# A change to a kernel

A Trainium2 kernel in raw Bass. Each change is traced through the code before it is run; then its result is given, and at the end why.

## The inputs

From the reference program:

~~~python
D_MODEL = 1024
BATCH = 1
SEQ = 128
DEPTH = 2
DEC_BATCH = 1
DEC_SEQ = 512
PAST_LEN = 128
GRID_W = 64
Q_BLOCK = 128
EPS = 1e-6
ROPE_THETA = 10000.0
N_MLA = (DEPTH + 1) // 2
N_GQA = DEPTH // 2
MLA_HEADS = 16
MLA_NOPE = 64
MLA_ROPE = 32
MLA_V = 64
Q_LORA = 384
KV_LORA = 256
KV_DIM = KV_LORA + MLA_ROPE
MLA_SCALE = 1.0 / math.sqrt(MLA_NOPE + MLA_ROPE)
GQA_HEADS = 16
GQA_KV_HEADS = 4
GQA_GROUP = GQA_HEADS // GQA_KV_HEADS
GQA_HEAD_DIM = 64
GQA_SCALE = 1.0 / math.sqrt(GQA_HEAD_DIM)
N_GROUPS = 4
EXPERTS_PER_GROUP = 4
N_EXPERTS = N_GROUPS * EXPERTS_PER_GROUP
TOP_K = 2
EXPERT_FF = 256
kernel_name = "hybrid_mla_gqa_hmoe_diffusion_step"
_drawn_inputs = setup_inputs
def setup_inputs(seed: int = 0) -> dict:
    key = jax.random.key(seed)
    ks = iter(jax.random.split(key, 40))
    f32 = jnp.float32
    D = D_MODEL
    def nrm(shape, scale):
        return scale * jax.random.normal(next(ks), shape, f32)
    def gain(shape):
        return 1.0 + 0.05 * jax.random.normal(next(ks), shape, f32)
    return {
        "x_prompt": nrm((BATCH, SEQ, D), 1.0),
        "x_sample": nrm((DEC_BATCH, DEC_SEQ, D), 1.0),
        "cache_mla": nrm((DEC_BATCH, N_MLA, PAST_LEN, KV_DIM), 1.0),
        "cache_gqa": nrm((DEC_BATCH, N_GQA, PAST_LEN, 2, GQA_KV_HEADS, GQA_HEAD_DIM), 1.0),
        "c": nrm((DEC_BATCH, D), 1.0),
        "c_ctx": nrm((D,), 1.0),
        "ada_w": nrm((DEPTH, D, 6 * D), 0.5 * D ** -0.5),
        "ada_b": nrm((DEPTH, 6 * D), 0.01),
        "norm_mix": gain((DEPTH, D)),
        "norm_ffn": gain((DEPTH, D)),
        "mla_w_dq": nrm((N_MLA, D, Q_LORA), D ** -0.5),
        "mla_q_norm": gain((N_MLA, Q_LORA)),
        "mla_w_uq": nrm((N_MLA, Q_LORA, MLA_HEADS * (MLA_NOPE + MLA_ROPE)), Q_LORA ** -0.5),
        "mla_w_dkv": nrm((N_MLA, D, KV_DIM), D ** -0.5),
        "mla_kv_norm": gain((N_MLA, KV_LORA)),
        "mla_w_uk": nrm((N_MLA, KV_LORA, MLA_HEADS, MLA_NOPE), KV_LORA ** -0.5),
        "mla_w_uv": nrm((N_MLA, KV_LORA, MLA_HEADS, MLA_V), KV_LORA ** -0.5),
        "mla_w_o": nrm((N_MLA, MLA_HEADS * MLA_V, D), (MLA_HEADS * MLA_V) ** -0.5),
        "gqa_w_qkv": nrm((N_GQA, D, (GQA_HEADS + 2 * GQA_KV_HEADS) * GQA_HEAD_DIM), D ** -0.5),
        "gqa_q_norm": gain((N_GQA, GQA_HEAD_DIM)),
        "gqa_k_norm": gain((N_GQA, GQA_HEAD_DIM)),
        "gqa_w_o": nrm((N_GQA, GQA_HEADS * GQA_HEAD_DIM, D), (GQA_HEADS * GQA_HEAD_DIM) ** -0.5),
        "moe_w_group": nrm((DEPTH, D, N_GROUPS), D ** -0.5),
        "moe_b_group": nrm((DEPTH, N_GROUPS), 0.01),
        "moe_w_expert": nrm((DEPTH, D, N_EXPERTS), D ** -0.5),
        "moe_b_expert": nrm((DEPTH, N_EXPERTS), 0.01),
        "moe_w_gate": nrm((DEPTH, N_EXPERTS, D, EXPERT_FF), D ** -0.5),
        "moe_w_up": nrm((DEPTH, N_EXPERTS, D, EXPERT_FF), D ** -0.5),
        "moe_w_down": nrm((DEPTH, N_EXPERTS, EXPERT_FF, D), EXPERT_FF ** -0.5),
        "final_norm": gain((D,)),
    }
def setup_inputs(seed=0):
    import zlib
    import numpy as np
    out = dict(_drawn_inputs(seed))
    spreads = {}
    factors = {'cache_mla': 4.451,
     'cache_gqa': 5.08,
     'ada_b': 3.662,
     'mla_q_norm': 8.0,
     'gqa_q_norm': 8.0,
     'moe_b_group': 5.744,
     'moe_b_expert': 8.0}
    for name, (base, spread) in spreads.items():
        noise = np.random.default_rng([zlib.crc32(name.encode()), seed]).standard_normal(out[name].shape)
        drawn = base * np.exp(spread * noise) if base else spread * noise
        out[name] = __import__('jax').numpy.asarray(drawn.astype(out[name].dtype))
    for name, factor in factors.items():
        out[name] = (out[name] * factor).astype(out[name].dtype)
    return out
~~~

## The kernel

This version passes the check below. Parts that the changes do not touch are left out, as marked.

~~~python
from contextlib import ExitStack
import numpy as np
import concourse.bass as bass
from concourse import mybir
F32 = mybir.dt.float32
I32 = mybir.dt.int32
ALU = mybir.AluOpType
ACT = mybir.ActivationFunctionType
AX = mybir.AxisListType
ds = bass.ds
P = 128
D = 1024
KD = D // P
NTILE = 5
# ... lines 15 to 19 left out
HEADS = 16
PAIR = HEADS // 2
# ... lines 22 to 26 left out
NG, EPG = 4, 4
NE = NG * EPG
NR = NG + NE
# ... lines 30 to 43 left out
STEPS = PAIR * PER_PAIR
# ... lines 45 to 48 left out
ADA_G = 4
ADA_Q = P // ADA_G
AW = 384
ADA_START = 6
ADA_ITEMS = [(0, a, min(AW, 2 * D - a)) for a in range(0, 2 * D, AW)] + [(0, a, min(AW, 6 * D - a)) for a in range(2 * D, 6 * D, AW)]
ADA_0 = len(ADA_ITEMS)
ADA_ITEMS += [(1, a, AW) for a in range(0, 6 * D, AW)]
ADA_ALL = len(ADA_ITEMS)
ADA_OFF = [D * sum(w for _, _, w in ADA_ITEMS[:j]) for j in range(ADA_ALL + 1)]
ADA_PART = {(0, 1): ADA_0, (1, 0): ADA_0 + 6, (1, 1): ADA_ALL}
ADA_FROM = (ADA_START, 8, 10, 12, 15, ADA_0)
ADA_SLOT = (0, 1, 2, 3, 5, 6, 4, 0, 1, 2, 3, 4, 0, 1, 2, 0, 1)
PART_ROWS = ((0, 2 * KD), (2 * KD, 6 * KD))
KCH, QCH = KEYS // 2, TOK // 2
MAKES = ("k", "k", "q", "q", "q", "q")
# ... lines 64 to 86 left out
C_EB = C_SEL + NR
# ... lines 88 to 98 left out
def bmid(ap, n):
    return ap.unsqueeze(1).broadcast_to([ap.shape[0], n, ap.shape[1]])
def blast(ap, n):
    return ap.unsqueeze(2).broadcast_to([ap.shape[0], ap.shape[1], n])
def split(ap, a):
    return ap.rearrange("p (a b) -> p a b", a=a)
# ... lines 105 to 117 left out
RWC = 32
def program(nc, ctx, A, O):
# ... lines 120 to 124 left out
    def S(name, layer=None):
        key = name if layer is None else f"{name}_{layer}"
        if key not in sems:
            sems[key] = ctx.enter_context(nc.semaphore(key))
        return sems[key]
# ... lines 130 to 134 left out
    modt = sb("modt", P)
    mod_vec = sb("mod_vec", 2 * P + 1)
    qkn_row = sb("qkn_row", 2 * HD)
    rbias, rw = sb("rbias", 2 * NR), sb("rw", KD * RWC)
# ... lines 139 to 150 left out
    modraw = [nc.dram_tensor(f"mod_raw{l}", (ADA_G, 2, 6 * D), F32).ap() for l in range(2)]
    modrow = [nc.dram_tensor(f"mod_rows{l}", (2, 6, D), F32).ap() for l in range(2)]
# ... lines 153 to 190 left out
    oT = (ar(21120, PAIR * TOK), ar(21504, PAIR * TOK))
    mod_raw = (ar(26624, AW), ar(26624 + AW, AW))
    modg, zeros = ar(27392, ADA_G * P), ar(25216, D)
    vecb = modg[:, 0:P]
    e_h, e_hT, e_junk, e_r, e_row = ar(0, NTILE * D), ar(6144, 2 * D), ar(8192, D), ar(9216, 1024), ar(11776, 4 * D)
# ... lines 196 to 224 left out
        half, at = divmod(it - 1, 2)
        return split(W_PT[half][h % 2], NB)[:, :, at * P:(at + 1) * P]
    PV0 = PAIR * NTILE
    CTX, HALF = 1, (2, 3)
    def wide_done(m, part):
        return PV0 + 3 * m + part
    def scores(s, keys):
        at = (s % 2) * 2 * BANK
# ... lines 233 to 245 left out
        at = m * TOK + it * P
        return oT[l][:, at:at + n * P]
    def ada_bank(j):
        return bank(6 + j % 2 if j < ADA_0 else 7, ADA_ITEMS[j][2])
    def ada_slot_of(j):
        return ADA_SLOT[j] if j < ADA_0 else (j - ADA_0) % 2
# ... lines 252 to 258 left out
    def ada_in(l, m):
        return [ADA_0 + 2 * m, ADA_0 + 2 * m + 1] if l == 0 else []
    def ada_between(t):
        return range(ADA_FROM[t], ADA_FROM[t + 1])
    def raw_stored(b, n):
        return 32 * sum(j % 2 == b for j in range(ADA_START, n))
# ... lines 265 to 298 left out
    first_inputs = [(vecb[0:VB_END], A["vec_b"]), (const[:, 0:C_ONE], A["const"][:, 0:C_ONE])]
    inputs = [(m_key[:, 0:KV], A["cache_mla"][0, 0]),
              (kvn_row, A["mla_kv_norm"][0:1, :].broadcast_to([P, KVL]))]
    late_inputs = [(const[:, C_ONE:], A["const"][:, C_ONE:]),
                   (qkn_row[:, 0:HD], A["gqa_q_norm"][0:1, :].broadcast_to([P, HD])),
                   (qkn_row[:, HD:2 * HD], A["gqa_k_norm"][0:1, :].broadcast_to([P, HD]))]
    for l in range(2):
        late_inputs.append((rbias[:, l * NR + NE:(l + 1) * NR], A["moe_b_group"][l:l + 1, :].broadcast_to([P, NG])))
        late_inputs.append((rbias[:, l * NR:l * NR + NE], A["moe_b_expert"][l:l + 1, :].broadcast_to([P, NE])))
    block = ctx.enter_context(nc.Block())
    @block.sync
    def _(sp):
        def load(sem, dst, src, kk):
            n = src.shape[1]
            half = (kk + 1) // 2 * (n // kk)
            sp.dma_start(dst[:, 0:half], src[:, 0:half]).then_inc(sem, 16)
            sp.dma_start(dst[:, half:n], src[:, half:n]).then_inc(sem, 16)
        def load_ada(j):
            if ada_freed(j):
                sp.wait_ge(S("ada_made"), ada_freed(j))
            src = A["ada_w"][ADA_OFF[j]:ADA_OFF[j + 1]].rearrange("(p n) -> p n", p=P)
            load(ada_landed(j)[0], ada_at(j), src, KD)
        def in_pieces(sem, dst, src):
            for a in range(0, dst.shape[1], PIECE):
                sp.dma_start(dst[:, a:a + PIECE], src[:, a:a + PIECE]).then_inc(sem, 16)
        def load_gu(l, e):
            in_pieces(landed(("gu", l, e)), slot_of(("gu", l, e)), A["moe_gu"][l, e])
        def load_dn(l, e):
# ... lines 327 to 335 stand in the diff
            load_dn(l, 0)
# ... lines 337 to 342 stand in the diff
                sp.wait_ge(S("gu_done", l), end)
                load_gu(l, e + RING_N)
                if e:
                    end = end_of(e - 1)
                    sp.wait_ge(S("y_done", l), end)
                    load_dn(l, e + RING_N - 1)
            end = end_of(NE - RING_N - 1)
            sp.wait_ge(S("y_done", l), end)
            load_dn(l, NE - 1)
            sp.wait_ge(S("h_ready"), NTILE * (l + 1))
            for v in range(2):
                sp.dma_start(gate_m[:, v * D:(v + 1) * D], modrow[l][v, 5:6, :].broadcast_to([P, D])).then_inc(S("gates_m"), 16)
            if l == 0:
                sp.dma_start(g_V[:, 0:NK], A["cache_gqa"][0, 0, :, 1].rearrange("t h d -> t (h d)")).then_inc(S("cache_landed"), 16)
                sp.dma_start(g_cache, A["cache_gqa"][0, 0, :, 0].rearrange("t h d -> t (h d)")).then_inc(S("cache_landed"), 16)
        def load_x(t):
            sp.dma_start(xt(t), A["x_sample"][0, (t - 1) * P:t * P, :]).then_inc(S(f"x_landed{t}"), 16)
        for j in range(ADA_START):
            load_ada(j)
        load_x(1)
        load(S("dq_landed"), w_dq, A["mla_w_dq"], KD)
        load(S("dkv_landed"), w_dkv, A["mla_w_dkv"], KD)
        for t in range(2, NTILE):
            load_ada(ADA_START + t - 2)
            load_x(t)
        load(S("ukv_landed"), w_uk, A["mla_w_uk"], 2)
        load(S("ukv_landed"), w_uv, A["mla_w_uv"], 2)
        for j in range(ADA_START + 3, ADA_0):
            load_ada(j)
        sp.wait_ge(S("ada_made"), 1 + max(j for j in range(ADA_0) if ada_slot_of(j) in (3, 4)))
        load(S("uq_landed"), w_uq, A["mla_w_uq"], 3)
        sp.wait_ge(S("ada_made"), ADA_0 - 2)
# ... lines 375 to 382 stand in the diff
            name = (f"qkv{b}", 1, 0)
            if b == 1:
                sp.wait_ge(gathered(0, 1), gathers(0, 0))
            if b < 2:
                end = end_of(NE - RING_N + b)
                sp.wait_ge(S("gu_done", 0), end)
# ... lines 389 to 394 stand in the diff
        experts(1)
        for t in range(NTILE):
            sp.wait_ge(S("y_ready"), t + 1)
            dst = O[0][0] if t == 0 else O[1][0, (t - 1) * P:t * P, :]
            sp.dma_start(dst, y_rows[:, t * D:(t + 1) * D]).then_inc(S("results_stored"), 16)
# ... lines 400 to 412 stand in the diff
            pool.dma_start(slots[a:b, :].rearrange("(p r) n -> p r n", r=n), bmid(zeros, n)).then_inc(S("table_zeroed"), 16)
        pool.wait_ge(S("table_zeroed"), 16 * ZEROINGS)
        for l in range(2):
            for t in range(NTILE):
                pool.wait_ge(S("slotted"), NTILE * l + t + 1)
                for c in range(2):
                    pool.indirect_dma_start(
                        slots, bass.IndirectOffsetOnAxis(ap=slot_i[:, 2 * t + c:2 * t + c + 1], axis=0),
                        e_h[:, t * D:(t + 1) * D], None).then_inc(S("rows_scattered"), 16)
            pool.wait_ge(S("rows_scattered"), 32 * NTILE * l + 16 * 2 * NTILE)
            wait_landed(pool, ("gu", l, FED))
            pool.nop().then_inc(S("gu_ready"), 1)
            for e in range(FED, NE):
                if FED < e < NE - 1:
                    wait_landed(pool, ("gu", l, e + 1))
                    pool.nop().then_inc(S("gu_ready"), 1)
                wait_landed(pool, ("dn", l, e))
                pool.nop().then_inc(S("dn_ready"), 1)
                if e == FED:
                    wait_landed(pool, ("gu", l, e + 1))
                    pool.nop().then_inc(S("gu_ready"), 1)
            pool.wait_ge(S("last_stored"), 16 * (RING_N + 1) * (l + 1))
            for t in range(NTILE):
                for c in range(2):
                    pool.indirect_dma_start(
                        e_g[t][:, c * D:(c + 1) * D], None, slots,
                        bass.IndirectOffsetOnAxis(ap=slot_i[:, 2 * t + c:2 * t + c + 1], axis=0))\
                        .then_inc(gathered(t, c), 16)
    @block.scalar
    def _(act):
        for dst, src in first_inputs:
            act.dma_start(dst, src).then_inc(S("first_inputs"), 16)
        act.dma_start(xt(0), A["x_prompt"][0]).then_inc(S("x_landed0"), 16)
# ... lines 446 to 456 left out
        def mod_out(j):
            act.wait_ge(S("ada_made"), j + 1)
            if 2 <= j < ADA_START + 2:
                act.wait_ge(S("mod_summed"), j - 1)
            if j >= ADA_START + 2:
                act.wait_ge(S(f"mod_raw_out{j % 2}"), raw_stored(j % 2, j))
            l, at, w = ADA_ITEMS[j]
            raw = mod_raw[j % 2][:, 0:w]
            act.activation(raw, ada_bank(j), ACT.Copy).then_inc(S("ada_out"), 1)
            if j >= ADA_START:
                act.wait_ge(S("ada_out"), j + 1)
                for v in range(2):
                    act.dma_start(modraw[l][:, v, at:at + w], raw[v::ADA_Q]).then_inc(S(f"mod_raw_out{j % 2}"), 16)
        def mod_fetch(l, part):
            for b in range(2):
                act.wait_ge(S(f"mod_raw_out{b}"), raw_stored(b, ADA_PART[l, part]))
            n = 2 * l + part - 1
            if n:
                act.wait_ge(S("mod_ready"), n)
            a, b = PART_ROWS[part]
            k = b - a
            for v in range(2):
                act.dma_start(split(modg[v * k:(v + 1) * k], ADA_G),
# ... lines 480 to 491 stand in the diff
            if t == 0:
                act.wait_ge(S("weighted"), l + 1)
            act.wait_ge(gathered(t, 0), gathers(l, t) if t else 16 * (l + 1))
            a = e_g[t][:, 0:D]
            act.activation(a, a, ACT.Copy, scale=w_pair[:, t:t + 1]).then_inc(S("scaled"), 1)
        def heads(l, hook):
            g = l * STEPS
            for s in range(STEPS + 2):
                if s >= 2:
                    j = s - 2
                    keys = step(j)[3]
                    act.wait_ge(S("p_turned"), g + j + 1)
                    m, it = step(j)[0:2]
                    if l == 0 and j >= 4:
                        act.wait_ge(S("pv_done"), (j - 4) // 2 + 1)
                    if l and m:
                        act.wait_ge(S("pv_done"), wide_done(m - 1, HALF[(it - 1) // 2] if it else CTX))
                    turned = ps[:, 4 * BANK:4 * BANK + keys]
                    act.activation(pt_out(l, j), split(turned, NB) if l and it else turned, ACT.Copy).then_inc(S("pt_ready"), 1)
                if s < STEPS:
                    keys = step(s)[3]
                    act.wait_ge(S("max_ready"), g + s + 1)
                    b = s % HEADS
                    act.activation(split(pbuf(l, s, keys), 2 if keys > P else 1), scores(s, keys), ACT.Exp, bias=hst[:, b:b + 1],
                                   accum_out=hsum[:, b:b + 1]).then_inc(S("exp_ready"), 1)
                    hook(l, *divmod(s, PER_PAIR))
        def key_out(m, c):
            act.wait_ge(S("made"), len(MAKES) * m + c + 1)
            at = (2 * m % 4) * KEYS + c * KCH
            act.activation(m_kT[0:NOPE, at:at + KCH], bank(7, KCH)[0:NOPE], ACT.Copy).then_inc(S("made_even"), 1)
        def hook(l, m, r):
            if l and m == 0 and r in Q_OUT_AT[0]:
                i = Q_OUT_AT[0].index(r)
                act.wait_ge(S("turned", 1), NKEYT + 1)
                out, in_ = last_query(i, 0)
                act.activation(out, in_, ACT.Copy, scale=SCALE[1]).then_inc(S("last_queries"), 1)
            if l == 0 and m + 1 < PAIR and r < 2:
                key_out(m + 1, r)
# ... lines 530 to 550 stand in the diff
                    act.wait_ge(S("logits_part"), NTILE * l + t - 1)
                hT = e_hT[:, (t % 2) * D:(t % 2 + 1) * D]
                if t == LAT:
                    act.wait_ge(S("half_turned"), l + 1)
                    act.activation(hT[:, 0:BANK], bank(0), ACT.Copy).then_inc(S("half_hT"), 1)
                    act.wait_ge(S("h_turned"), NTILE * l + t + 1)
                    act.activation(hT[:, BANK:D], bank(1), ACT.Copy).then_inc(S("hT_out"), 1)
                else:
                    act.wait_ge(S("h_turned"), NTILE * l + t + 1)
                    act.activation(hT, ps[:, 0:D], ACT.Copy).then_inc(S("hT_out"), 1)
            def parts_out(t):
# ... lines 562 to 567 stand in the diff
                mod_fetch(1, 0)
            for t in range(NTILE + 2):
                if 2 <= t:
                    parts_out(t - 2)
                if 1 <= t <= NTILE:
                    hT_out(t - 1)
                if t < LAT:
                    act.wait_ge(S("mix_out"), NTILE * l + t + 1)
                    square(t, e_junk)
                if t == LAT:
                    act.wait_ge(S("half_out"), l + 1)
                    act.activation(e_junk[:, 0:BANK], xt(LAT)[:, 0:BANK], ACT.Square, accum_out=ssq_half[:])
                    act.wait_ge(S("mix_out"), NTILE * (l + 1))
                    act.activation(e_junk[:, BANK:D], xt(LAT)[:, BANK:D], ACT.Square, accum_out=ssq[:, LAT:NTILE]).then_inc(S("squared"), 1)
                    act.drain()
                if t < NTILE:
                    root(f"ffn{l}", t, t + 1, t)
            act.wait_ge(S("shifted"), l + 1)
            act.activation(r_ex, r_sh, ACT.Exp).then_inc(S("r_exp"), 1)
            act.activation(table_of[:], ones[:, 0:1], ACT.Silu)
            def sil(t, u):
# ... lines 589 to 723 left out
        for t in range(LAT):
# ... lines 725 to 730 left out
            if t:
                act.wait_ge(S("qk_ready"), t)
# ... lines 733 to 736 left out
            if t == 0:
                act.wait_ge(S("qk_ready"), 1)
# ... lines 739 to 761 left out
        act.dma_start(norm_row, A["final_norm"].unsqueeze(0).broadcast_to([P, D])).then_inc(S("final_landed"), 16)
# ... lines 763 to 773 left out
    def _(dve):
# ... lines 775 to 779 left out
        def modulation(l, part):
            n = 2 * l + part
            rows = 2 * (PART_ROWS[part][1] - PART_ROWS[part][0])
            dve.wait_ge(S("mod_landed"), 64 * n)
            if n == 2:
                dve.wait_ge(S("mod_stored"), 32)
            m = modt[0:rows, :]
            nc.vector.tensor_reduce(m, modg[0:rows].rearrange("p (g n) -> p n g", g=ADA_G), AX.X, ALU.add)
            settle()
            nc.vector.tensor_tensor(m, m, mod_vec[0:rows, 0:P], ALU.add)
            settle()
            nc.vector.scalar_tensor_tensor(m, m, mod_vec[0:rows, 2 * P:2 * P + 1], mod_vec[0:rows, P:2 * P],
                                           ALU.add, ALU.mult).then_inc(S("mod_ready"), 1)
            if part == 0:
                dve.wait_ge(S("mod_turned"), 1)
                nc.vector.tensor_copy(modc[:, MODC * l:MODC * (l + 1)], bank(4 - l, MODC))
                settle()
# ... lines 797 to 845 left out
        def heads(l, hook):
# ... lines 847 to 863 left out
            if l == 0:
                latent_out(PAIR - 1)
            else:
                prompt_out(1, PAIR - 1)
                half_out(PAIR - 1, 0)
                half_out(PAIR - 1, 1)
        def key_out(m, c):
            dve.wait_ge(S("made"), len(MAKES) * m + c + 1)
            at = ((2 * m + 1) % 4) * KEYS + c * KCH
            nc.vector.tensor_copy(m_kT[0:NOPE, at:at + KCH], bank(7, KCH)[NOPE:P]).then_inc(S("made_out"), 1)
        def query_out(m, i):
            dve.wait_ge(S("made"), len(MAKES) * m + 3 + i)
# ... lines 876 to 879 left out
        def hook(l, m, r):
            if l == 0 and m + 1 < PAIR and r in MAKE_AT:
# ... lines 882 to 886 left out
            if l == 0 and m and r == 4:
                if m == PAIR - 1:
                    dve.wait_ge(S("table_zeroed"), 16 * ZEROINGS)
                latent_out(m - 1)
            if l == 0 and r == PROMPT_AT + 1:
                prompt_out(l, m)
            if l and m:
                if r == CTX_OUT - PER_PAIR:
                    prompt_out(l, m - 1)
                for half in range(2):
                    if r == HALF_OUT[half] - PER_PAIR:
                        half_out(m - 1, half)
            if l and m == 0 and r in Q_ROPE_AT:
                i = Q_ROPE_AT.index(r)
                if i < 2:
                    times(LAT, i, 0, HEADS)
                else:
                    settle()
                    rope_g(LAT, 0, HEADS)
            if l and m == 0 and r in Q_OUT_AT[1]:
                i = Q_OUT_AT[1].index(r)
# ... lines 908 to 915 stand in the diff
            if t == 1:
                dve.wait_ge(S("late_inputs"), 16 * len(late_inputs))
            dve.wait_ge(S("proj_squared", 0), t + 1)
            nc.vector.tensor_scalar(pst[:, 2:3], pst[:, 0:1], 1.0 / QL, EPS, ALU.mult, ALU.add)
            nc.vector.tensor_scalar(pst[:, 3:4], pst[:, 1:2], 1.0 / KVL, EPS, ALU.mult, ALU.add).then_inc(S("proj_mean"), 1)
            dve.wait_ge(S("proj_root"), t + 1)
            nc.vector.reciprocal(pst[:, 6:8], pst[:, 4:6])
            settle()
            if t >= 2:
                dve.wait_ge(S("turned", 0), t)
            j = t if t > 0 else 5
            key = m_key[:, j * KV:(j + 1) * KV]
            nc.vector.tensor_scalar(m_ql[:, (t % 2) * QL:(t % 2 + 1) * QL], bank(2, QL), pst[:, 6:7], None, ALU.mult)
            nc.vector.scalar_tensor_tensor(key[:, 0:KVL], bank(3, KVL), pst[:, 7:8], kvn_row, ALU.mult, ALU.mult)
            pe_ = bank(3, ROPE, KVL)
            if t == 0:
                nc.vector.tensor_copy(key[:, KVL:KV], pe_).then_inc(S("proj_out", 0), 1)
            else:
                cs, sn = m_rope[:, 0:ROPE], m_rope[:, ROPE:2 * ROPE]
                at = (t - 1) * ROPE
# ... lines 936 to 963 left out
        def rope_g(t, a, b):
            n = (b - a) * HD // 2
            out = split(qk_cols(t, a, b), n)
            rope(out[..., 0], out[..., 1], split(qk_work(t, 0, a, b), n), split(qk_work(t, 1, a, b), n)).then_inc(S("qk_ready"), 1)
            settle()
        def post_g(t):
# ... lines 970 to 978 left out
            if t == 0:
                q, k = qk_cols(0, 0, HEADS), qk_cols(0, HEADS, ALL_HEADS)
                nc.vector.tensor_tensor(split(q, HEADS), split(q, HEADS), bmid(qkn_row[:, 0:HD], HEADS), ALU.mult)
                nc.vector.tensor_tensor(split(k, KVH), split(k, KVH), bmid(qkn_row[:, HD:2 * HD], KVH), ALU.mult).then_inc(S("qk_ready"), 1)
# ... lines 983 to 1024 left out
        T_LG, T_SC, T_M, T_MX, T_O = (R_FREE + k for k in (0, NR, 2 * NR, 2 * NR + G5, 2 * NR + 2 * G5))
        T_E2 = T_O + NR
# ... lines 1027 to 1040 left out
        def pick(l, t):
            lg, o, m = rt(T_LG, NR), rt(T_O, NR), rt(T_M, G5)
            dve.wait_ge(S("logits"), NTILE * l + t + 1)
            op(nc.vector.tensor_tensor(lg, bank(2, NR, P), rbias[:, l * NR:(l + 1) * NR], ALU.add)).then_inc(S("logits_in"), 1)
            first_max(o, lg, m, rt(T_MX, G5), rt(T_SC, NR), G5)
            op(nc.vector.scalar_tensor_tensor(rt(T_E2, NE), o[:, 0:NE], MASKED, lg[:, 0:NE], ALU.mult, ALU.add))
            first_max(rt(T_O2, NE), rt(T_E2, NE), rt(T_M2, NG), rt(T_MX2, NG), rt(T_SC, NE), NG)
            og, m12 = o[:, NE:NR], rt(T_M12, 2 * NE)
# ... lines 1049 to 1057 left out
            nc.vector.tensor_scalar(rt(R_SH + t * NG, NG), lg[:, NE:NR], m[:, NG:G5], None, ALU.subtract)
# ... lines 1059 to 1134 left out
        def experts(l):
            dve.wait_ge(S("gates_a"), 32 * l + 16 * 2)
            dve.wait_ge(S("rows_e"), 64 * l + 16 * 4)
            if l == 0:
                modulation(1, 0)
            for t in range(LAT):
# ... lines 1141 to 1146 left out
                nc.vector.tensor_tensor(h, xt(t), e_row[:, 2 * v * D:(2 * v + 1) * D], ALU.mult)
# ... lines 1148 to 1151 left out
                nc.vector.scalar_tensor_tensor(h, h, rstd[:, t:t + 1], e_row[:, (2 * v + 1) * D:(2 * v + 2) * D],
# ... lines 1153 to 1155 left out
            for half in range(2):
# ... lines 1157 to 1162 left out
                nc.vector.tensor_tensor(h[:, c], x[:, c], e_row[:, 2 * D:3 * D][:, c], ALU.mult)
# ... lines 1164 to 1169 left out
            for half in range(2):
                c = slice(half * BANK, (half + 1) * BANK)
                nc.vector.scalar_tensor_tensor(h[:, c], h[:, c], rstd[:, LAT:NTILE], e_row[:, 3 * D:4 * D][:, c],
# ... lines 1173 to 1185 left out
                nc.vector.transpose(e_xsT[:, c].rearrange("p (k r b) -> p k r b", k=KD, b=XB),
                                    e_xs[:, c].rearrange("p (r a k) -> p k r a", k=KD, a=XB)).then_inc(S("xsT_ready", l), 1)
            def hid(t, u):
                dve.wait_ge(S("sil_ready", l), t + 1)
                c = nth(u, FF)
                nc.vector.tensor_tensor(e_hid[:, c], bank(gu_bank(u), FF, FF), e_sil[:, c], ALU.mult).then_inc(S("hid_ready", l), 1)
            def hidT(t, u):
                dve.wait_ge(S("hid_turned", l), t + 1)
                nc.vector.tensor_copy(e_hidT[:, nth(u, FF)], bank(4, FF)).then_inc(S("hidT_ready", l), 1)
            dve.wait_ge(S("first_fed"), l + 1)
            for x in range(FED):
                nc.vector.tensor_copy(split(e_xsT[:, nth(x, D)][:, 0:BANK], KD // 2),
                                      split(ps[:, 4 * BANK:6 * BANK], KD // 2)[:, :, x * P:(x + 1) * P]).then_inc(S("xsT_ready", l), 1)
            dve.wait_ge(S("counted"), l + 1)
            routing(l, lambda: hid(0, 0))
            R = rounds_needed(dve, l)
            with dve.Fori(0, ROUNDS) as i:
                with dve.If(i < R):
                    for u in range(RING_N):
                        hidT(i * RING_N + u, u)
# ... lines 1206 to 1211 stand in the diff
                if k + 1 < SLOT_TILES - LOOPED:
                    hid(R * RING_N + (k + 1), k + 1)
        def combine(l, t):
            if t == 0:
                dve.wait_ge(S("gates_m"), 32 * l + 32)
            dve.wait_ge(S("scaled"), NTILE * l + t + 1)
            if t == 0:
                dve.wait_ge(gathered(0, 1), gathers(l, 0))
            a, b = e_g[t][:, 0:D], e_g[t][:, D:2 * D]
            v = 0 if t == 0 else 1
            nc.vector.scalar_tensor_tensor(a, b, w_pair[:, NTILE + t:NTILE + t + 1], a, ALU.mult, ALU.add)
            settle()
            last = nc.vector.tensor_tensor(a, a, gate_m[:, v * D:(v + 1) * D], ALU.mult)
            if l:
                last.then_inc(S("gated"), 1)
                return
            settle()
            nc.vector.tensor_tensor(xt(t), xt(t), a, ALU.add).then_inc(S("combined", l), 1)
        def final(t):
            row_stats("end", t, t + 1, t)
# ... lines 1232 to 1260 left out
    def _(pe):
# ... lines 1262 to 1266 left out
        def ada(j):
            c = cond[:].rearrange("p (v k) -> p k v", v=2)
            pe.wait_ge(*ada_landed(j))
            if 2 <= j < ADA_0:
                pe.wait_ge(S("ada_out"), j - 1)
            w = split(ada_at(j), KD)
            for r in range(KD // ADA_G):
                for g in range(ADA_G):
                    k = ADA_G * r + g
                    last = mm(ada_bank(j)[ADA_Q * g:ADA_Q * g + 2, :], c[:, k], w[:, k], start=r == 0, stop=r == KD // ADA_G - 1)
            last.then_inc(S("ada_made"), 1)
        def turn_mods(l):
            pe.wait_ge(S("mod_ready"), 2 * l)
            turn(bank(4 - l, MODC), modt[0:MODC, :], MODC).then_inc(S("mod_turned"), 1)
# ... lines 1281 to 1306 left out
        def mix(l, it, part):
            if it == 0 and part == 0:
                pe.wait_ge(S("wo_landed", l), 64)
                pe.wait_ge(S("oT_latent"), PAIR + l * 2 * PAIR)
                pe.wait_ge(S("oT_prompt"), (l + 1) * PAIR)
                pe.wait_ge(S("pt_ready"), (l + 1) * STEPS)
            if it >= 2 and part == 0:
                pe.wait_ge(S("mix_out"), l * NTILE + it - 1)
            half, ks = part // 2, range(KD // 2 * (part % 2), KD // 2 * (part % 2 + 1))
# ... lines 1316 to 1318 left out
            if part == 1 and it == LAT:
                last.then_inc(S("half_mixed"), 1)
            if part == 3:
                last.then_inc(S("mixed"), 1)
        def spare_free(l, m, r):
            more = l == 0 and m + 1 < PAIR
            pe.wait_ge(S("made_out"), len(MAKES) * (m + 1) + sum(at < r for at in MAKE_AT) if more else len(MAKES) * PAIR)
            pe.wait_ge(S("made_even"), 2 * (m + 1) + sum(at < r for at in MAKE_AT[0:2]) if more else 2 * PAIR)
            pe.wait_ge(S("ada_out"), ADA_0 + 2 * m + sum(at < r for at in ADA_AT) if l == 0 else ADA_ALL)
            if l * PAIR + m + (r > PROMPT_AT):
                pe.wait_ge(S("oT_prompt"), l * PAIR + m + (r > PROMPT_AT))
        def heads(l, score, v_of, hook):
# ... lines 1331 to 1344 left out
            def context(m):
                pe.wait_ge(S("pt_ready"), g + m * PER_PAIR + 2)
                if m:
                    pe.wait_ge(S("oT_latent"), PAIR + 2 * m)
                else:
                    pe.wait_ge(S("oT_prompt"), PAIR)
# ... lines 1351 to 1354 left out
            def unit(m, half, j):
                if j == 0:
                    pe.wait_ge(S("pt_ready"), g + m * PER_PAIR + 6 + 4 * half)
                    if half:
                        pe.wait_ge(S("oT_prompt"), PAIR + m + 1)
                    elif m:
                        pe.wait_ge(S("oT_latent"), PAIR + 2 * m - 1)
# ... lines 1362 to 1366 left out
            def wide(s):
                for half in range(2):
                    m, j = divmod(s - HALF_AT[half], PER_PAIR)
                    if 0 <= m < PAIR and j < NB:
                        unit(m, half, j)
                m, r = divmod(s - CTX_AT, PER_PAIR)
                if 0 <= m < PAIR and r == 0:
# ... lines 1374 to 1424 left out
        def turn_keys_g(t):
            if t >= 0:
                pe.wait_ge(S("qk_ready"), t + 1)
# ... lines 1428 to 1454 left out
        pe.wait_ge(S("ada_out"), ADA_0)
        def make(m, i):
            if MAKES[i] == "k":
# ... lines 1458 to 1467 left out
            last.then_inc(S("made"), 1)
# ... lines 1469 to 1477 left out
        for i in range(len(MAKES)):
            if i == 1:
                pe.wait_ge(S("turned_out", 0), NKEYT)
            if i == MAKES.index("q"):
# ... lines 1482 to 1487 left out
        def score_m(s):
# ... lines 1489 to 1492 left out
            if s % PER_PAIR == 0:
                pe.wait_ge(S("made_out"), len(MAKES) * (m + 1))
# ... lines 1495 to 1501 left out
        def hook(l, m, r):
            if l and m == 0 and r == Q_TURN_AT:
                pe.wait_ge(S("qk_ready"), NTILE + 1)
                turn_queries_g(LAT, 6).then_inc(S("turned", 1), 1)
            if l == 0 and m + 1 < PAIR and r in MAKE_AT:
# ... lines 1507 to 1513 left out
        def experts(l):
# ... lines 1515 to 1524 left out
            def logits_part(t):
# ... lines 1526 to 1528 left out
                for r in range(KD // ADA_G):
                    if t == LAT and r:
                        pe.wait_ge(S("hT_out"), NTILE * l + NTILE)
                    for g in range(ADA_G):
                        k = ADA_G * r + g
                        last = mm(bank(2, P)[RWC * g:RWC * (g + 1)], rw[:, k * RWC:(k + 1) * RWC],
                                  e_hT[:, (t % 2) * D + k * P:(t % 2) * D + (k + 1) * P], start=r == 0, stop=r == KD // ADA_G - 1)
                last.then_inc(S("logits_part"), 1)
            def logits(t):
                pe.wait_ge(S("parts_out"), NTILE * l + t + 1)
                mm(bank(2, NR, P), e_LT, const[:, C_SEL:C_SEL + NR], start=True, stop=True).then_inc(S("logits"), 1)
            def rank(t):
                pe.wait_ge(S("picked"), NTILE * l + t + 1)
                M, before = e_r[:, R_M + t * NE:R_M + (t + 1) * NE], e_r[:, R_BEF + t * NE:R_BEF + (t + 1) * NE]
                last = mm(bank(3, NE, t * NE), tri, M, start=True, stop=t == 0)
                if t:
                    last = mm(bank(3, NE, t * NE), ones, before, start=False, stop=True)
                last.then_inc(S("ranked"), 1)
                if t == NTILE - 1:
                    mm(bank(0, NE), ones, before, start=True, stop=False)
                    mm(bank(0, NE), ones, M, start=False, stop=True).then_inc(S("counted"), 1)
            def feed_first(t, half):
                if t == 0:
                    pe.wait_ge(S("mix_out"), NTILE * l + LAT + half)
                pe.wait_ge(S("first_chosen"), NTILE * l + t + 1)
                n = FED * P
                for k in range(half * KD // 2, (half + 1) * KD // 2):
                    last = mm(ps[:, 4 * BANK + k * n:4 * BANK + (k + 1) * n], e_h[:, t * D + k:(t + 1) * D:KD], e_first[t],
                              start=t == 0 and k * n % BANK == 0, stop=t == NTILE - 1 and (k + 1) * n % BANK == 0)
                if t == NTILE - 1:
                    last.then_inc(S("second_fed" if half else "first_fed"), 1)
            for t in range(NTILE):
# ... lines 1561 to 1567 stand in the diff
                    logits(t - 2)
                mix(l, t, 2)
                mix(l, t, 3)
                if t >= 2:
                    rank(t - 2)
                if t >= 1:
                    turn_h(t - 1)
                if l == 0 and t == 0:
                    turn_mods(1)
            feed_first(0, 0)
            logits_part(NTILE - 2)
            feed_first(0, 1)
            logits(NTILE - 2)
            turn_h(NTILE - 1)
            logits_part(NTILE - 1)
            logits(NTILE - 1)
            rank(NTILE - 2)
            for t in range(1, NTILE - 2):
                feed_first(t, 0)
                feed_first(t, 1)
            rank(NTILE - 1)
# ... lines 1589 to 1678 left out
        def last_sums():
            def part(t, rows, first):
# ... lines 1681 to 1683 left out
            for t in range(LAT):
                if t == LAT - 1:
                    pe.wait_ge(S("last_stored"), 16 * (RING_N + 1) * 2)
                part(t, xt(t), True)
            for t in range(NTILE):
                pe.wait_ge(S("gated"), t + 1)
                part(t, e_g[t][:, 0:D], False).then_inc(S("combined", 1), 1)
                if t == 1:
                    pe.wait_ge(S("y_ready"), 1)
                    part(LAT, xt(LAT), True)
# ... lines 1694 to 1696 left out
def constants():
    c = np.zeros((P, C_END), np.float32)
    c[:, C_ID:C_ID + P] = np.eye(P)
# ... lines 1700 to 1702 left out
    c[:, C_TRI:C_TRI + P] = np.triu(np.ones((P, P)), 1)
    t = np.arange(LAT * P)
    row, col = (t // GRID_W).astype(np.float32), (t % GRID_W).astype(np.float32)
    for dim, at_c, at_s in ((ROPE, C_CM, C_SM), (HD, C_CG, C_SG)):
        axis = dim // 2
        inv = np.power(np.float32(10000.0), -np.arange(0, axis, 2, dtype=np.float32) / np.float32(axis)).astype(np.float32)
        ang = np.concatenate([row[:, None] * inv, col[:, None] * inv], axis=1)
        for f, at in ((np.cos, at_c), (np.sin, at_s)):
            v = np.repeat(f(ang).astype(np.float32), 2, axis=1).reshape(LAT, P, dim)
            c[:, at:at + LAT * dim] = v.transpose(1, 0, 2).reshape(P, LAT * dim)
    q = np.zeros((P, TOK), np.float32)
    q[0:QD] = SCALE[0]
    lanes = np.concatenate([c[:, at:at + LAT * ROPE].reshape(P, LAT, ROPE).transpose(2, 1, 0).reshape(ROPE, LAT * P)
                            for at in (C_CM, C_SM)])
    q[NOPE:QD, P:] = lanes[0:ROPE] * np.float32(SCALE[0])
    q[QD:P, P:] = lanes[ROPE:] * np.float32(SCALE[0]) * np.where(np.arange(ROPE) % 2, 1, -1).astype(np.float32)[:, None]
    c[:, C_CQ:C_CQ + TOK] = q
    c[:, C_R4:C_R4 + NG] = NG - np.arange(NG)
    e = np.arange(NE)
    c[:, C_TT:C_TT + SLOT_TILES] = np.arange(SLOT_TILES)
    c[:, C_RND:C_RND + ROUNDS] = SLOT_TILES - LOOPED + RING_N * np.arange(ROUNDS) - NE
    c[:, C_OV:C_OV + NTILE] = P * np.arange(NTILE)
    for g in range(ADA_G):
        c[RWC * g:RWC * g + NR, C_SEL:C_SEL + NR] = np.eye(NR)
    c[:, C_EB:C_EB + NE] = CAP * np.arange(NE)
    c[:, C_EA:C_EA + NE] = CAP * e - P * np.where(e < FIXED, FIXED - 1, e)
    c[:, C_GS:C_GS + NE] = np.where(e, np.maximum(e, FIXED), -SLOT_TILES)
    c[:, C_GE:C_GE + NE] = e + 1
    c[:, C_MORE:C_MORE + 2] = (FIXED - 1, FIXED - 2)
    c[:, C_MOD:C_MOD + NE // RING_N] = RING_N * np.arange(1, NE // RING_N + 1) + 1
# ... lines 1733 to 1735 left out
    for x in range(FED):
        c[:, C_IO + x * P:C_IO + (x + 1) * P] = x * CAP + np.arange(P)
    return c
def by_partition(w):
    return np.ascontiguousarray(w.reshape(-1, P, w.shape[1]).transpose(1, 0, 2).reshape(P, -1))
def kernel(**inputs):
    import concourse.bacc as bacc
    from concourse.bass_utils import run_bass_kernel_spmd
    a = {n: np.ascontiguousarray(np.asarray(x)) for n, x in inputs.items()}
    small = ("c", "c_ctx", "ada_b", "norm_mix", "norm_ffn", "mla_q_norm")
    lay = {n: x for n, x in a.items() if n not in small}
    one, no = np.ones((KD, P), np.float32), np.zeros((KD, 1), np.float32)
    rows = []
    for l in range(2):
        gain = {1: a["norm_mix"][l].reshape(KD, P), 4: a["norm_ffn"][l].reshape(KD, P)}
        for v in range(2):
            for c in range(6):
                bias = a["ada_b"][l].reshape(6, KD, P)[c]
                rows.append(np.concatenate([bias, gain.get(c, one), no + (c in gain)], axis=1))
    lay["vec_m"] = np.ascontiguousarray(np.concatenate(rows))
    lay["vec_b"] = np.concatenate([a["c_ctx"].reshape(-1, P), a["c"].reshape(-1, P), a["mla_q_norm"].reshape(-1, P),
                                   a["ada_b"][0].reshape(-1, P)[0:2 * KD], a["norm_mix"][0].reshape(-1, P)])
    uq = a["mla_w_uq"].reshape(QL, HEADS, QD)
    turned = uq[:, :, NOPE:].reshape(QL, HEADS, ROPE // 2, 2)[..., ::-1].reshape(QL, HEADS, ROPE)
    lay["mla_w_uq"] = by_partition(np.concatenate([uq, turned], axis=2).reshape(QL, HEADS * P))
    lay["mla_w_uk"] = by_partition(a["mla_w_uk"].reshape(KVL, HEADS * NOPE))
    lay["mla_w_uv"] = by_partition(a["mla_w_uv"].reshape(KVL, HEADS * VD))
    lay["mla_w_dq"], lay["mla_w_dkv"] = by_partition(a["mla_w_dq"][0]), by_partition(a["mla_w_dkv"][0])
    lay["ada_w"] = np.concatenate([by_partition(a["ada_w"][l][:, at:at + w]).reshape(-1) for l, at, w in ADA_ITEMS])
    for n in ("mla_w_o", "gqa_w_qkv", "gqa_w_o"):
        lay[n] = np.stack([by_partition(a[n][0][:, c:c + BANK]) for c in range(0, a[n].shape[2], BANK)])
# ... lines 1767 to 1772 stand in the diff
    shapes = ((1, P, D), (1, LAT * P, D), (1, 1, P, KV), (1, 1, P, 2, KVH, HD))
    O = [nc.dram_tensor(f"out_{i}", s, F32, kind="ExternalOutput").ap() for i, s in enumerate(shapes)]
    with ExitStack() as ctx:
        program(nc, ctx, A, O)
    r = run_bass_kernel_spmd(nc, [{f"in_{n}": x for n, x in lay.items()}], core_ids=[0])
    return tuple(r.results[0][f"out_{i}"] for i in range(len(shapes)))
~~~

## The check

Each version is built for the chip and then run in the instruction-level simulator with its race detector on. The run must end, and the outputs must be finite and agree with the reference within bounds. A version can fail by a data race, a semaphore race, a deadlock, NaN or inf, wrong values, a read of memory that it has not written, or a refusal by the build. The simulator fills memory that was never written with NaN and refuses most reads of bytes that still belong to an earlier tile.

## Change 1, to the kernel above

~~~diff
--- before.py
+++ after.py
@@ -327,9 +327,37 @@
             in_pieces(landed(("dn", l, e)), slot_of(("dn", l, e)), A["moe_w_down"][l, e])
         def end_of(e):
             return sp.value_load(ends[0:1, e:e + 1], min_val=1, max_val=SLOT_TILES)
+        def mod_fetch(l, part):
+            for b in range(2):
+                sp.wait_ge(S(f"mod_raw_out{b}"), raw_stored(b, ADA_PART[l, part]))
+            n = 2 * l + part - 1
+            if n:
+                sp.wait_ge(S("mod_ready"), n)
+            a, b = PART_ROWS[part]
+            k = b - a
+            for v in range(2):
+                sp.dma_start(split(modg[v * k:(v + 1) * k], ADA_G),
+                             modraw[l][:, v, a * P:b * P].rearrange("g (k p) -> k g p", p=P)).then_inc(S("mod_landed"), 16)
+                at = (2 * l + v) * 6 * KD
+                sp.dma_start(mod_vec[v * k:(v + 1) * k, :], A["vec_m"][at + a:at + b]).then_inc(S("mod_landed"), 16)
+        def mod_store(l):
+            sp.wait_ge(S("mod_ready"), 2 * l + 1)
+            k = 4 * KD
+            for v in range(2):
+                sp.dma_start(modrow[l][v, 2:6].rearrange("c (k p) -> (c k) p", p=P), modt[v * k:(v + 1) * k, :])\
+                    .then_inc(S("mod_stored"), 16)
+        def rows_e_in(l):
+            sp.wait_ge(S("mod_stored"), 32 * (l + 1))
+            for v in range(2):
+                for n, c in ((0, 4), (1, 3)):
+                    at = (2 * v + n) * D
+                    sp.dma_start(e_row[:, at:at + D], modrow[l][v, c:c + 1, :].broadcast_to([P, D])).then_inc(S("rows_e"), 16)
+            sp.dma_start(rw[:], A["moe_router"][l]).then_inc(S("router_landed"), 16)
         def experts(l):
             load_gu(l, 0)
             if l:
+                sp.wait_ge(S("qk_ready"), NTILE + 1)
+                rows_e_in(1)
                 sp.wait_ge(S("pv_done"), wide_done(PAIR - 1, HALF[1]))
             load_gu(l, 1)
             sp.wait_ge(S("mixed"), NTILE * (l + 1))
@@ -337,6 +365,8 @@
             load_gu(l, 2)
             load_dn(l, 1)
             load_dn(l, 2)
+            if l == 0:
+                mod_fetch(1, 1)
             sp.wait_ge(S("routed"), l + 1)
             for e in range(NE - RING_N):
                 end = end_of(e)
@@ -375,8 +405,13 @@
         load(S("wo_landed", 0), w_wo0, A["mla_w_o"][0], KD)
         for j in range(ADA_0, ADA_ALL):
             load_ada(j)
+            if j == ADA_0 + 1:
+                mod_fetch(0, 1)
+            if j == ADA_0 + 3:
+                mod_store(0)
         sp.wait_ge(S("made"), len(MAKES) * PAIR)
         load(S("wo_landed", 0), w_wo1, A["mla_w_o"][1], KD)
+        rows_e_in(0)
         sp.wait_ge(S("ada_made"), ADA_ALL)
         experts(0)
         for b in range(3):
@@ -389,6 +424,7 @@
             else:
                 sp.wait_ge(gathered(0, 1), gathers(0, 0))
             in_pieces(landed(name), slot_of(name), A["gqa_w_qkv"][b])
+        mod_store(1)
         sp.wait_ge(S("projected"), NTILE + NTILE)
         load(S("wo_landed", 1), w_wo0, A["gqa_w_o"][0], KD)
         load(S("wo_landed", 1), w_wo1, A["gqa_w_o"][1], KD)
@@ -400,13 +436,12 @@
         sp.wait_ge(S("results_stored"), 16 * NTILE)
     @block.gpsimd
     def _(pool):
-        pool.memset(rw[:], 0.0).then_inc(S("pool_cleared"), 1)
         pool.wait_ge(S("projected"), 1)
         for dst, src in late_inputs:
             pool.dma_start(dst, src).then_inc(S("late_inputs"), 16)
         pool.wait_ge(S("turned_out", 0), NKEYT)
         pool.memset(zeros, 0.0).then_inc(S("pool_cleared"), 1)
-        pool.wait_ge(S("pool_cleared"), 2)
+        pool.wait_ge(S("pool_cleared"), 1)
         for a in range(0, ROWS, KD * P):
             b = min(a + KD * P, ROWS)
             n = (b - a) // P
@@ -480,12 +515,6 @@
                               modraw[l][:, v, a * P:b * P].rearrange("g (k p) -> k g p", p=P)).then_inc(S("mod_landed"), 16)
                 at = (2 * l + v) * 6 * KD
                 act.dma_start(mod_vec[v * k:(v + 1) * k, :], A["vec_m"][at + a:at + b]).then_inc(S("mod_landed"), 16)
-        def mod_store(l):
-            act.wait_ge(S("mod_ready"), 2 * l + 1)
-            k = 4 * KD
-            for v in range(2):
-                act.dma_start(modrow[l][v, 2:6].rearrange("c (k p) -> (c k) p", p=P), modt[v * k:(v + 1) * k, :])\
-                    .then_inc(S("mod_stored"), 16)
         def rows_in(dst, l, c, v, sem):
             act.dma_start(dst, modrow[l][v, c:c + 1, :].broadcast_to([P, D])).then_inc(sem, 16)
         def scale(l, t):
@@ -530,21 +559,6 @@
             for j, at in zip(ada_in(l, m), ADA_AT):
                 if r == at:
                     mod_out(j)
-            if (m, r) == (0, 3):
-                mod_fetch(l, 1)
-            if (m, r) == (0, 8):
-                mod_store(l)
-            if (m, r) == (7, 6):
-                act.wait_ge(S("mod_stored"), 32 * (l + 1))
-                act.wait_ge(S("made"), len(MAKES) * PAIR)
-                for v in range(2):
-                    for n, c in ((0, 4), (1, 3)):
-                        rows_in(e_row[:, (2 * v + n) * D:(2 * v + n + 1) * D], l, c, v, S("rows_e"))
-                act.wait_ge(S("pool_cleared"), 1)
-                act.dma_start(split(rw[:], KD)[:, :, NE:NR], A["moe_w_group"][l].rearrange("(k p) n -> p k n", p=P))\
-                    .then_inc(S("router_landed"), 16)
-                act.dma_start(split(rw[:], KD)[:, :, 0:NE], A["moe_w_expert"][l].rearrange("(k p) n -> p k n", p=P))\
-                    .then_inc(S("router_landed"), 16)
         def experts(l):
             def hT_out(t):
                 if t >= 2:
@@ -562,6 +576,7 @@
                 act.wait_ge(S("logits_part"), NTILE * l + t + 1)
                 act.activation(e_LT, bank(2, P), ACT.Copy).then_inc(S("parts_out"), 1)
             act.wait_ge(S("pv_done"), wide_done(PAIR - 1, HALF[1]) if l else PV0)
+            act.wait_ge(S("mod_stored"), 32 * (l + 1))
             for v in range(2):
                 rows_in(gate_a[:, v * D:(v + 1) * D], l, 2, v, S("gates_a"))
             if l == 0:
@@ -908,8 +923,8 @@
                 dve.wait_ge(S("turned", 1), NKEYT + 1)
                 out, in_ = last_query(i, 1)
                 nc.vector.tensor_scalar(out, in_, SCALE[1], None, ALU.mult).then_inc(S("last_queries"), 1)
-            if (m, r) == (0, 7):
-                modulation(l, 1)
+            if l == 0 and (m, r) == (0, 7):
+                modulation(0, 1)
         def post_m(t):
             if t == 0:
                 dve.wait_ge(S("inputs"), 16 * len(inputs))
@@ -1206,6 +1221,8 @@
                         xsT(i * RING_N + (u + 2), u + 2, i)
                         hid(i * RING_N + (u + 1), u + 1)
             for k in range(SLOT_TILES - LOOPED):
+                if l == 0 and k == 1:
+                    modulation(1, 1)
                 hidT(R * RING_N + k, k)
                 if k + 2 < SLOT_TILES - LOOPED:
                     xsT(R * RING_N + (k + 2), k + 2, R)
@@ -1561,7 +1578,7 @@
                 mix(l, t, 0)
                 if t >= 2:
                     if t == 2:
-                        pe.wait_ge(S("router_landed"), 32 * l + 32)
+                        pe.wait_ge(S("router_landed"), 16 * (l + 1))
                     logits_part(t - 2)
                 mix(l, t, 1)
                 if t >= 2:
@@ -1767,6 +1784,9 @@
     up = np.stack([lay.pop(n).reshape(2, NE, P, KD, FF) for n in ("moe_w_gate", "moe_w_up")], axis=4)
     lay["moe_gu"] = np.ascontiguousarray(up.reshape(2, NE, P, SLOT))
     lay["moe_w_down"] = np.stack([np.stack([by_partition(a["moe_w_down"][l, e]) for e in range(NE)]) for l in range(2)])
+    router = np.concatenate([lay.pop("moe_w_expert"), lay.pop("moe_w_group")], axis=2)
+    router = np.concatenate([router, np.zeros((2, D, RWC - NR), np.float32)], axis=2)
+    lay["moe_router"] = np.stack([by_partition(router[l]) for l in range(2)])
     lay["const"] = constants()
     nc = bacc.Bacc("TRN2", target_bir_lowering=False, num_devices=1)
     A = {n: nc.dram_tensor(f"in_{n}", x.shape, mybir.dt.from_np(x.dtype), kind="ExternalInput").ap() for n, x in lay.items()}
~~~

### Trace

1. The hunks, in order.
- SP gains `mod_fetch`, `mod_store` and `rows_e_in`, touching `modg`, `mod_vec`, `modt`, `modrow`, `e_row`, `rw`, and `mod_raw_out*`, `mod_ready`, `mod_landed`, `mod_stored`, `rows_e`, `router_landed`.
- `experts(1)` on SP calls `rows_e_in(1)` after `qk_ready` 6; `experts(0)` calls `mod_fetch(1, 1)` before `routed`.
- The SP load loop calls `mod_fetch(0, 1)` at j = `ADA_0 + 1` and `mod_store(0)` at `ADA_0 + 3`; `rows_e_in(0)` follows `w_wo1`.
- `mod_store(1)` follows the qkv loads.
- Pool loses the `rw` memset; its `pool_cleared` wait goes from 2 to 1.
- ACT loses `mod_store` and three hook blocks, and gains a `mod_stored` wait before `gate_a`.
- DVE moves `modulation(1, 1)` from heads(1) to the tail of experts(0), k = 1.
- PE waits `router_landed` at `16 * (l + 1)`.
- The host builds `moe_router`.

2. ADA counts. Layer 0 has ceil(2048/384) = 6 items plus ceil(4096/384) = 11, so `ADA_0` = 17. Layer 1 has 16, so `ADA_ALL` = 33. Stored items start at 6. For `mod_fetch(0, 1)`, `raw_stored(0, 17)` covers 6, 8, ..., 16: 6 × 32 = 192. `raw_stored(1, 17)` covers 7, ..., 15: 160. Those items hold columns 2D to 6D, the 32 rows that `PART_ROWS[1]` wants for each of two vectors.

3. Can ACT's later increments meet the SP wait too soon? Item 18 adds to `mod_raw_out0`, but `mod_out(18)` first executes `act.wait_ge(S(f"mod_raw_out{j % 2}"), raw_stored(j % 2, j))`, value 192. Item 17 likewise waits for 160. An increment past the threshold is issued only after every earlier one arrived, so the partial-DMA-count hazard that the Trainium skill's DMA page describes does not arise.

4. `mod_landed` now has two issuing queues. Each fetch adds 4 × 16 = 64, and the DVE waits are 64, 128 and 192. Can the ACT fetch (1, 0) run beside SP's (0, 1)? It waits `mod_ready` ≥ 1, incremented by `modulation(0, 1)`, which itself waited for 64. SP's (1, 1) waits `mod_ready` ≥ 2. The fetches are therefore serial, and `modg` and `mod_vec` are not rewritten under the DVE reads.

5. `vecb` shares bytes with `modg`. Might the early SP fetch overwrite it before its last reader? The fetch waits for stored items up to 16, whose sums come after PE work with `cond`. The lines that read `vecb` are left out. The dependency of the sums on that setup points the safe way, but its complete closure lies outside the printed lines.

6. Does `mod_store(0)` deadlock SP? Before it come loads 17 to 20. Load 20 needs a slot freed by item 18; `ada_in(0, 0)` is [17, 18], so PE makes that during m = 0. `mod_store(0)` then waits `mod_ready` 1, produced by the DVE hook at (0, 7) from `mod_landed` 64, already issued by SP. Items 19 and 20 for m = 1 were loaded first. The next blocked load, 21, belongs to m = 2. No cycle.

7. `modt` across stores. `modulation(1, 0)` has n = 2 and waits `mod_stored` 32, so store 0 has completed before the overwrite. `modulation(1, 1)` overwrites it after the same DVE stream passed `dve.wait_ge(S("mod_turned"), 1)`, hence after PE's transpose. `mod_store(1)` waits for `mod_ready` 3. No later modulation exists, so `modt` is stable during that store.

8. `modulation(1, 1)` moves. SP's fetch waits `raw_stored(b, 33)`: 14 even and 13 odd items, 448 and 416, all from heads(0). It also waits `mod_ready` 2, from the start of DVE experts(0), which needs `gates_a`, `rows_e`, `mod_landed` 128 and `mod_turned`. SP issued `rows_e_in(0)` earlier; ACT issues `gate_a` and fetch (1, 0) with no wait on later SP work; PE calls `turn_mods(1)` at t = 0. SP continues to `routed`. By the tail DVE has its 192 in prospect. `SLOT_TILES - LOOPED` is not printed, so k = 1 existing is assumed; were it absent, `mod_store(1)` would hang, but `hid(..., k + 1)` and `k + 2` both suggest a longer tail.

9. `modg` at 27392 to 27904 is now live from early experts(0) to the tail rather than in heads(1). Is another expert buffer there? The addresses of the ring and `e_xs`, `e_xsT`, `e_hid` are left out. Printed ranges such as `e_h`, `e_hT`, `e_junk`, `e_r` and `e_row` end by 15872 and do not meet it. `modg` already had to survive into experts(0) for part (1, 0), though only to its beginning. No printed conflict.

10. Gates and rows. ACT's removed hook carried the `mod_stored` wait for `gate_a`; the new `act.wait_ge(S("mod_stored"), 32 * (l + 1))` replaces it. SP's `rows_e_in` carries its own. `rows_e` gets 4 × 16 per layer, matching `64 * l + 16 * 4`. Layer 1 reaches 64 on `mod_stored` only after both SP stores, so `modrow[1]` has landed.

11. `e_row`, 11776 to 15872, is written earlier than before. Layer 0 keeps `made` 48, now on SP, but loses the (7, 6) position in ACT's stream. Could layer 1's ada slots or a key buffer be there? `rows_e_in(0)` precedes `sp.wait_ge(S("ada_made"), ADA_ALL)`, so this would matter, but `ada_at` and the key addresses are omitted. For layer 1 the guard is `qk_ready` 6: tile 0 once, tiles 1 to 3 once, the last tile twice. It covers the last rope. PE's later `turn_queries_g(LAT, 6)` still reads the rotated columns, whose addresses are also omitted. The layer 0 readers of `e_row` precede that rope on DVE.

12. Router. The host joins 16 expert columns, 4 group columns and 12 zeros: [2, 1024, 32]. `by_partition` gives [128, 256] with chunk k at columns 32k, the layout in `rw[:, k * RWC:(k + 1) * RWC]`. All 256 columns are written, so the removed memset leaves no NaN. One DMA gives 16, and the PE threshold is 16 then 32. Layer 1's write follows `qk_ready` 6; DVE had waited for all layer 0 `logits`, which follow PE's `logits_part` reads. Closed.

13. Pool. The only printed remaining `pool_cleared` increment is the `zeros` memset, and the wait is 1; the ACT waiter is deleted. The table DMAs remain behind the memset.

14. `experts(1)` on SP waits `qk_ready` 6 before `load_gu(1, 1)`. That count comes from DVE in heads(1), m = 0, which needs qkv loads already issued, not the second gate/up slot. `mod_store(1)` precedes `projected` and depends on the layer 0 tail, already progressing. No cycle appears.

15. Weighing. Counts, layouts and data chains agree in every printed line. The riskiest new access is the earlier `e_row` write, guarded by `sp.wait_ge(S("made"), len(MAKES) * PAIR)` and `sp.wait_ge(S("qk_ready"), NTILE + 1)`. If an omitted address overlaps, the failure would be a data race. The forecast is a pass, with that reservation.

Verdict before the run: it passes the check (chance of passing: 72 in 100).

### Result

The version passed the check. It also gave the right result on a Trainium2 chip.

## Why change 1 passed

A near version failed with a data race:

~~~text
RaceCondition: Single-core race (core 0)
READ(mod_rows1) without proper synchronization with prior op WRITE(mod_rows1) that updates mod_stored to 48, but this READ only waited on mod_stored >= 32. Both are SDMA packets (numbered per (queue, engine) ring, over the whole run, in the order their producers registered them): prior is packets on HWDGE queue of SP (qSPDynamicHW) engines 0,1,2,3,4,5,6,7,8,9,10,11,12,13,14,15 (#211 on engine 0); current is packets on HWDGE queue of Activation (qActDynamicHW) engines 0,1,2,3,4,5,6,7,8,9,10,11,12,13,14,15 (#141 on engine 0): different DMA queues, and nothing but a waited semaphore orders packet [cut]
[cut]
~~~

From that version to this one:

~~~diff
--- before.py
+++ after.py
@@ -577,4 +577,5 @@
                 act.activation(e_LT, bank(2, P), ACT.Copy).then_inc(S("parts_out"), 1)
             act.wait_ge(S("pv_done"), wide_done(PAIR - 1, HALF[1]) if l else PV0)
+            act.wait_ge(S("mod_stored"), 32 * (l + 1))
             for v in range(2):
                 rows_in(gate_a[:, v * D:(v + 1) * D], l, 2, v, S("gates_a"))
~~~

The place that the near version breaks is the read of `modrow[l]` into `gate_a`. ACT used to store those rows and wait for `mod_stored` at (7, 6) itself. The change moves both the store and the `e_row` wait to SP, so that wait no longer covers ACT's read. The line that keeps it right is `act.wait_ge(S("mod_stored"), 32 * (l + 1))` before the `gate_a` loads.

Each layer's store is two DMAs of 16, so the threshold is 32 for layer 0 and 64 for layer 1. The near version differs only by lacking this line. Its message has an SP write of `mod_rows1` that takes `mod_stored` to 48, which is the first DMA of `mod_store(1)`, and an ACT-queue read ordered only after 32. The read is likely `rows_in(gate_a...)` with l = 1, the printed ACT read of those rows.

`pv_done` comes from attention work and does not prove that the store landed. The rule is in the message, "nothing but a waited semaphore orders packet", and the Trainium skill's DMA page agrees: only the full completion count shows that the data has landed.

At 64 all four stores have completed, so no partial count can satisfy the wait.

The trace in hindsight. The forecast was right. Step 10 decided it: it matched the removed ACT wait with its replacement, and the counts 32 and 64 hold on recount. Step 15 ranked the `e_row` write as riskiest, while the near version's run shows the `gate_a` read was the exposed one. Step 8 is wrong in a detail: of the items behind the counts 448 and 416, only 17 to 32 are made in heads(0). Items 6 to 16 are out before it, since PE waits for `ada_out` at `ADA_0` before its first `make`. The `mod_ready` 2 increment also does not need `mod_turned`, which DVE waits for only after it. The two counts and the conclusion of the step stand.

Steps 5, 9 and 11 rested on omitted readers or addresses, and step 8 assumed that k = 1 exists. For this version the run settles those doubts: no race, hang or wrong value appeared, and the chip gave the right result too.

To carry over. When a DRAM store and its semaphore wait move to another engine's queue, list every reader of that buffer left on the old engine and check that each now waits for the full completion count itself or through a chain of waits.
